# A change to a kernel

A Trainium2 kernel in raw Bass. Each change is traced through the code before it is run; then its result is given, and at the end why.

## The inputs

From the reference program:

~~~python
D_MODEL = 1024
BATCH = 1
SEQ = 256
DEPTH = 1
DEC_BATCH = 1
DEC_SEQ = 512
PAST_LEN = 128
POOL_WINDOWS = (2, 4, 8, 16)
N_POOL_GROUPS = 4
POOL_GROUP_DIM = D_MODEL // 8
POOL_DIM = N_POOL_GROUPS * POOL_GROUP_DIM
N_ATT_HEADS = 8
ATT_HEAD_DIM = D_MODEL // (2 * N_ATT_HEADS)
ATT_V_DIM = 2 * ATT_HEAD_DIM
ATT_DIM = N_ATT_HEADS * ATT_V_DIM
QKV_DIM = 3 * ATT_DIM
IN_DIM = POOL_DIM + QKV_DIM
ROPE_THETA = 10000.0
Q_BLOCK = 128
N_BRANCHES = 2
PEER_HEADS = 8
PEER_KEYS = 128
PEER_EXPERTS = PEER_KEYS * PEER_KEYS
PEER_TOPK = 16
PEER_KEY_DIM = 128
PEER_HALF = PEER_KEY_DIM // 2
TOKEN_CHUNK = 128
NORM_EPS = 1e-6
kernel_name = "hybrid_pool_diffattn_peer_encoder"
_drawn_inputs = setup_inputs
def setup_inputs(seed: int = 0) -> dict:
    key = jax.random.key(seed)
    ks = jax.random.split(key, 32)
    f32 = jnp.float32
    nrm = lambda k, shape, s: jax.random.normal(k, shape, dtype=f32) * s
    L, D = DEPTH, D_MODEL
    return {
        "x_prompt": nrm(ks[0], (BATCH, SEQ, D), 1.0),
        "x_sample": nrm(ks[1], (DEC_BATCH, DEC_SEQ, D), 1.0),
        "c_prompt": nrm(ks[2], (BATCH, D), 1.0),
        "c_sample": nrm(ks[3], (DEC_BATCH, D), 1.0),
        "w_ada": nrm(ks[4], (L, D, 6 * D), D ** -0.5),
        "b_ada": nrm(ks[5], (L, 6 * D), 0.02),
        "g_norm1": 1.0 + nrm(ks[6], (L, D), 0.02),
        "w_in": nrm(ks[7], (L, D, IN_DIM), D ** -0.5),
        "pool_w": nrm(ks[8], (L, N_POOL_GROUPS, POOL_GROUP_DIM, POOL_GROUP_DIM), POOL_GROUP_DIM ** -0.5),
        "pool_scale": 1.0 + nrm(ks[9], (L, POOL_DIM), 0.1),
        "w_pool_out": nrm(ks[10], (L, POOL_DIM, D), POOL_DIM ** -0.5),
        "lam_q1": nrm(ks[11], (L, ATT_HEAD_DIM), 0.1),
        "lam_k1": nrm(ks[12], (L, ATT_HEAD_DIM), 0.1),
        "lam_q2": nrm(ks[13], (L, ATT_HEAD_DIM), 0.1),
        "lam_k2": nrm(ks[14], (L, ATT_HEAD_DIM), 0.1),
        "g_sub": 1.0 + nrm(ks[15], (L, ATT_V_DIM), 0.02),
        "w_att_out": nrm(ks[16], (L, ATT_DIM, D), ATT_DIM ** -0.5),
        "w_gate": nrm(ks[17], (L, D, N_BRANCHES * D), D ** -0.5),
        "b_gate": nrm(ks[18], (L, N_BRANCHES * D), 0.02),
        "w_out": nrm(ks[19], (L, D, D), D ** -0.5),
        "g_norm2": 1.0 + nrm(ks[20], (L, D), 0.02),
        "w_peer_q": nrm(ks[21], (L, D, PEER_HEADS * PEER_KEY_DIM), D ** -0.5),
        "peer_keys": nrm(ks[22], (L, PEER_HEADS, 2, PEER_KEYS, PEER_HALF), PEER_HALF ** -0.5),
        "peer_u": nrm(ks[23], (L, PEER_EXPERTS, D), D ** -0.5),
        "peer_v": nrm(ks[24], (L, PEER_EXPERTS, D), PEER_HEADS ** -0.5),
        "g_final": 1.0 + nrm(ks[25], (D,), 0.02),
    }
def setup_inputs(seed=0):
    import zlib
    import numpy as np
    out = dict(_drawn_inputs(seed))
    spreads = {}
    factors = {'g_norm1': 3.728,
     'lam_k1': 3.525,
     'lam_q2': 3.7,
     'lam_k2': 4.762,
     'g_sub': 15.879,
     'b_gate': 7.79,
     'g_norm2': 9.541,
     'g_final': 7.405}
    for name, (base, spread) in spreads.items():
        noise = np.random.default_rng([zlib.crc32(name.encode()), seed]).standard_normal(out[name].shape)
        drawn = base * np.exp(spread * noise) if base else spread * noise
        out[name] = __import__('jax').numpy.asarray(drawn.astype(out[name].dtype))
    for name, factor in factors.items():
        out[name] = (out[name] * factor).astype(out[name].dtype)
    return out
~~~

## The kernel

This version passes the check below. Parts that the changes do not touch are left out, as marked.

~~~python
from contextlib import ExitStack
import numpy as np
import concourse.bass as bass
from concourse import mybir
F32 = mybir.dt.float32
F32R = mybir.dt.float32r
U32 = mybir.dt.uint32
ALU = mybir.AluOpType
ACT = mybir.ActivationFunctionType
AX = mybir.AxisListType
P = 128
D = 1024
KC = D // P
HEADS = 8
HALF = 64
TOPK = 16
SEQS = (256, 512)
# ... lines 18 to 27 left out
SEARCH_BODIES = 5
CROWDED = 29
# ... lines 30 to 46 left out
C_ID, C_ONE, C_ROT, C_IOTA, C_EDGE, C_N = 0, 128, 256, 384, 512, 512 + 4 * 16
V_G1, V_G2, V_BADA, V_BGATE, V_PSC, V_GSUB, V_LAM, V_N = 0, 8, 16, 64, 80, 84, 85, 85 + 4 * 64
def after(eng, sem, n):
    if isinstance(n, int) and n <= 0:
        return
    eng.wait_ge(sem, n)
def build(nc, consts, params, rope, keys, pool_w, g_final, x_t, weights, c_rows, table, rows_in, outs):
    with ExitStack() as ctx:
        def sb(name, shape, dt=F32):
            return ctx.enter_context(nc.sbuf_tensor(name, shape, dt))
        def sem(name):
            return ctx.enter_context(nc.semaphore(name))
# ... lines 59 to 61 left out
        x1_dram = scratch("x1_scratch", blocks, P, D)
        xg_dram = scratch("xg_scratch", 2, P, D)
        score_dram = scratch("score_scratch", blocks * HEADS, P, 2 * P)
        gt2_dram = scratch("gt2_scratch", 2, P, D)
# ... lines 66 to 69 left out
        iota = cst[:, C_IOTA:C_IOTA + P]
# ... lines 71 to 83 left out
        gsum = sb("gsum", [P, 16])
        pick_e, pick_g = sb("pick_e", [P, SLOTS], U32), sb("pick_g", [P, SLOTS])
        fin = sb("fin", [P, 16])
# ... lines 87 to 89 left out
        f_x1b, f_yb = sb("f_x1b", [P, 4, D]), sb("f_yb", [P, 4, D])
        trunk_memory = ExitStack()
        def trunk_sb(name, shape, dt=F32):
            return trunk_memory.enter_context(nc.sbuf_tensor(name, shape, dt))
# ... lines 94 to 139 left out
        place[0] = base_topk + KC * SMAX
        sc = lay(2, 4 * 2 * P)
        x1tok = lay(2, D)
        gt2row = lay(D)
# ... lines 144 to 155 stand in the diff
        hot1, hot2, hot2g = (hot_memory.enter_context(nc.sbuf_tensor(n, [P, 2, 4, P], F32))
                             for n in ("hot1", "hot2", "hot2g"))
        hot_memory.close()
        c_hi, c_lo = sb("c_hi", [P, 2, SMAX], F32R), sb("c_lo", [P, 2, SMAX], F32R)
# ... lines 160 to 162 left out
        late = whole(staged[:])[:, 0:5 * D].rearrange("p (x n) -> p x n", x=5)
        f_gf, f_gt2, f_x1a = late[:, 0, :], (late[:, 1, :], late[:, 2, :]), late[:, 3:5, :]
        dot, cf = small[:, 8:12], small[:, 12:16]
        sums, var = fin[:, 0:6], fin[:, 8:14]
        ps = ctx.enter_context(nc.psum_tensor("ps", [P, 8, 512], F32))
# ... lines 168 to 176 left out
        scaled, n_rounded, n_split = sem("scaled"), sem("n_rounded"), sem("n_split")
# ... lines 178 to 193 left out
        x1_turned, x1_copied, x1_stored = sem("x1_turned"), sem("x1_copied"), [sem("x1_stored0"), sem("x1_stored1")]
# ... lines 195 to 202 left out
        shifted, exped, sel_ready, sel_turned, sel_copied, expert_ready = (
            sem("shifted"), sem("exped"), sem("sel_ready"), sem("sel_turned"), sem("sel_copied"), sem("expert_ready"))
        hot1_ready, hot2_ready, hot2g_ready = sem("hot1_ready"), sem("hot2_ready"), sem("hot2g_ready")
        g_done, g_copied = sem("g_done"), sem("g_copied")
        picked = sem("picked")
        gates_stored = [sem("gates_stored0"), sem("gates_stored1")]
        raw_in = [sem("raw_in%d" % i) for i in range(4)]
        hi_ready, lo_ready, tile_done = sem("hi_ready"), sem("lo_ready"), sem("tile_done")
# ... lines 211 to 218 left out
        fin_in, x1b_in, y_ready, y_squared, y_var, y_rstd, y_final, y_stored = (
            sem("fin_in"), sem("x1b_in"), sem("y_ready"), sem("y_squared"), sem("y_var"),
# ... lines 221 to 223 left out
        def all_done(eng):
            n = phases[id(eng)] = phases.get(id(eng), 0) + 1
            eng.drain()
            eng.sem_inc(phase, 1)
# ... lines 228 to 233 left out
        def load_scores(eng, early, s):
            after(eng, score_free, s if early else s + 15)
            u, slot = (s, 0) if early else (s + 16, s % 2)
            eng.dma_start(score_in[:, slot].rearrange("p a n -> p (a n)"),
# ... lines 238 to 249 stand in the diff
            if k < 4 * CROWDED:
                return (k - 4 * SEARCH_BODIES,)
            return tuple(range(96 + 4 * (k - 4 * CROWDED), 100 + 4 * (k - 4 * CROWDED)))
        def search_of(k):
            if k < 4 * SEARCH_BODIES - 2:
                return k // 2, (0, 1) if k % 2 == 0 else (2, 3)
            if k < 4 * SEARCH_BODIES or k // 4 + 4 > 31:
# ... lines 257 to 262 left out
        qbase = [0, HEADS * SEQS[0] // P]
        tbase = [0, SEQS[0] // P]
        @block.sync
        def _(sp):
# ... lines 267 to 272 stand in the diff
                return weights[bass.ds(u, 1)].rearrange("a p n -> (a p) n")
            for u in range(ADA_RING):
                load_unit(weights[u], u)
            for g, S in enumerate(SEQS):
# ... lines 277 to 312 left out
                for tb in range(S // P):
                    sp.wait_ge(x1_copied, tbase[g] + tb + 1)
                    sp.dma_start(x1_dram[tbase[g] + tb], x1tok[:, tb % 2, :]).then_inc(x1_stored[tb % 2], 16)
                if g + 1 < len(SEQS):
                    sp.wait_ge(x1_copied, tbase[g] + S // P)
                    sp.wait_ge(scaled, 2 * KC)
# ... lines 319 to 321 left out
                sp.dma_start(gt2_dram[g], gt2row).then_inc(gt2_stored, 16)
                for h in range(HEADS):
                    sp.wait_ge(keyed_copied, 8 * g + h + 1)
                    dst = score_dram.rearrange("(t h) p n -> h p t n", h=HEADS)[h, :, tbase[g]:tbase[g] + S // P, :]
# ... lines 326 to 333 left out
                        sp.dma_start(xg_dram[x], xg_row[:, x, :]).then_inc(xg_stored, 16)
                for j in range(2):
                    sp.wait_ge(x1_stored[j], 16 * (tbase[g] + S // P) // 2)
                    sp.wait_ge(scores_stored[j], 64 * (g + 1))
# ... lines 338 to 348 stand in the diff
            def load_gates(i, half):
                after(sp, coef_ready, 4 * i - 4)
                src = gate_dram[:, :, bass.ds(4 * i, 4), :]
                sp.dma_start(gate_in[:, half].rearrange("p q j s -> p q (j s)"),
                             src.rearrange("q p j s -> p q (j s)")).then_inc(gate_loaded[half], 16)
            def load_act(i, t):
                after(sp, c_lo_ready, 4 * i + (t - 3))
# ... lines 356 to 363 stand in the diff
                sp.dma_start(x_tok[:, x, :], xg_dram[x]).then_inc(x_in, 16)
            for k in range(P):
                i, t = k // 4, k % 4
                load_tile(k + 4)
                if t == 0 and 0 < i < SEARCH_BODIES:
                    load_scores(sp, False, 2 * i + 1)
                if t == 2 and i < SEARCH_BODIES - 1:
                    load_scores(sp, False, 2 * i + 2)
                if t == 0 and SEARCH_BODIES <= i < 27:
                    load_scores(sp, False, i + 5)
                if k == P - 1:
# ... lines 375 to 391 stand in the diff
                    sp.wait_ge(lo_ready, K - 3)
                    sp.dma_start(raw[:, t, :], table[bass.ds(4 * i + (t + 4), 1), :, D:2 * D].rearrange("a p n -> (a p) n")
                                 ).then_inc(raw_in[t], 16)
                    load_act(i + 1, t)
# ... lines 396 to 406 stand in the diff
                for half in range(2):
                    i = 2 * ii + half
                    for t in range(4):
                        step(i, t, half)
# ... lines 411 to 416 stand in the diff
                sp.wait_ge(y_final, 3 + j)
                sp.dma_start(outs[1][0, j * P:(j + 1) * P, :], f_yb[:, j, :]).then_inc(y_stored, 16)
            sp.wait_ge(y_stored, 96)
        @block.tensor
        def _(pe):
            mm = nc.tensor.matmul
            pe.wait_ge(consts_in, 32)
            for g, S in enumerate(SEQS):
# ... lines 425 to 463 left out
                after(pe, keyed_copied, 8 * g)
# ... lines 465 to 494 left out
                def head(h, par_, do_proj, do_att):
# ... lines 496 to 522 left out
                    def project(x, i, bank, free_sem=None, free_n=0, part=(0, 1)):
                        after(pe, free_sem, free_n)
# ... lines 525 to 676 left out
                pe.wait_ge(x1_copied, tbase[g] + B)
# ... lines 678 to 719 left out
            def score(k, t):
                pe.wait_ge(lo_ready, k + 1)
# ... lines 722 to 727 left out
            def combine(k, t, start=False, stop=False):
                pe.wait_ge(lo_ready, k + (P + 1))
# ... lines 730 to 743 left out
            def gate_step(s, parity, taken):
                pe.wait_ge(sel_copied, taken)
                pe.wait_ge(hot1_ready, s + 1)
                pe.wait_ge(hot2g_ready, s + 1)
# ... lines 748 to 751 left out
                last.then_inc(g_done, 1)
# ... lines 753 to 792 left out
        def _(act):
            A = nc.scalar.activation
            act.wait_ge(consts_in, 32)
            act.wait_ge(c_in, 16)
            for x in range(2):
                A(sigm[:, 4 * x:4 * x + 4], c_row[:, 4 * x:4 * x + 4], ACT.Sigmoid).then_inc(c_sigmoid, 1)
            act.wait_ge(lam_dot, 1)
            A(small[:, 2:4], small[:, 0:2], ACT.Exp).then_inc(lam_exp, 1)
            for g, S in enumerate(SEQS):
                B = S // P
                nsq = 2 * KC * g
                def squares(n0):
                    for c in range(KC):
                        if c >= 2:
                            act.wait_ge(sq_summed, n0 + c - 1)
                        A(sq[:, c % 2, 0:S], hbuf[:, c, 0:S], ACT.Square).then_inc(sq_ready, 1)
# ... lines 809 to 811 left out
                if g == 0:
                    act.wait_ge(var_ready, 1)
                    A(rstd[:, 0:S], rstd[:, 0:S], ACT.Sqrt).then_inc(rstd_ready, 1)
# ... lines 815 to 818 left out
                if g:
                    act.wait_ge(var_ready, 2 * g + 1)
                    A(rstd[:, 0:S], rstd[:, 0:S], ACT.Sqrt).then_inc(rstd_ready, 1)
                def shift(n, dst, c):
                    act.wait_ge(scaled, KC * (2 * g + n) + c + 1)
# ... lines 824 to 826 left out
                def split_weights(j, u, i, later=0):
                    act.wait_ge(unit_in[u % 2], 16 * later + 16 * (u // 2 + 1))
                    o = (u % 2) * UNIT + i * TILE
                    nc.scalar.copy(w_hi[:, j, :], ring[:, o:o + TILE]).then_inc(w_hi_ready, 1)
                if g == 0:
                    for c in range(KC):
                        act.wait_ge(scaled, c + 1)
                        A(n_plain[c], hbuf[:, c, 0:S], ACT.Identity, bias=mod[:, c, 0:1]).then_inc(n_shifted, 1)
# ... lines 835 to 838 left out
                for c in range(4):
                    act.wait_ge(p_done, 4 * g + c + 1)
                    nc.scalar.copy(pbuf[:, c, PAD:PAD + S], ps[:, c % 2, 0:S]).then_inc(p_copied, 1)
# ... lines 842 to 845 left out
                def root_variance(x):
                    half = ovar[:, x * HEADS // 2:(x + 1) * HEADS // 2, 0:S]
                    act.wait_ge(o_var, 8 * g + (x + 1) * HEADS // 2)
                    A(half, half, ACT.Sqrt).then_inc(o_rstd, 1)
# ... lines 850 to 856 left out
                def head(h, par_, do_proj, do_att):
# ... lines 858 to 862 left out
                    def expo(j):
# ... lines 864 to 866 left out
                        for m in range(2):
                            last = A(expd[:, pe_, m, 0:S], score_bank(j, m), ACT.Exp,
                                     bias=small[:, 4 + 2 * pe_ + m:5 + 2 * pe_ + m], scale=HALF ** -0.5,
# ... lines 870 to 877 left out
                    def raw_out(x, i, bank):
                        act.wait_ge(proj[x], hg + 1)
                        if x == "v":
                            after(act, v_turned, hg)
                            nc.scalar.copy(vh[:, 0, 0:S], ps[:, bank, 0:S]).then_inc(vt_copied, 1)
                        else:
                            after(act, roped[x], hg)
                            nc.scalar.copy(qkraw[:, i, 0:S], ps[:, bank, 0:S]).then_inc(copied[x], 1)
                    def mix_out(c):
                        act.wait_ge(mix_done, 4 * g + c + 1)
                        A(pdif[:, c, 0:S], ps[:, 7, 0:S], ACT.Copy,
                          scale=par[:, V_PSC + c:V_PSC + c + 1]).then_inc(mix_copied, 1)
# ... lines 890 to 902 left out
                    if do_att:
# ... lines 904 to 910 left out
                        nc.scalar.copy(vh[:, 1, 0:S], ps[:, 7 - 2 * two, 0:S]).then_inc(copied["v"], 1)
# ... lines 912 to 950 left out
                    if do_att:
                        act.wait_ge(pv_done, hg)
                        after(act, o_summed, hg - 1)
                        A(sq[:, 0, 0:S], ps[:, 1, 0:S], ACT.Square).then_inc(o_squared, 1)
# ... lines 955 to 957 left out
                        nc.scalar.copy(dst, ps[:, 1, 0:S]).then_inc(o_copied, 1)
# ... lines 959 to 975 left out
                def round_z(c):
                    act.wait_ge(z_ready, 8 * g + c + 1)
                    nc.scalar.copy(n_hi[:, c, 0:S], zbuf[:, c, 0:S]).then_inc(z_rounded, 1)
                for c in range(KC):
# ... lines 980 to 988 left out
                    for m in range(2):
                        last = A(expd[:, c % 2, m, 0:S], ps[:, zbanks[c % 2][m], 0:S], ACT.Sigmoid,
                                 bias=par[:, V_BGATE + 8 * m + c:V_BGATE + 8 * m + c + 1])
# ... lines 992 to 1005 left out
                def x1_out(t):
                    act.wait_ge(x1_turned, tbase[g] + t + 1)
                    if t >= 2:
                        act.wait_ge(x1_stored[t % 2], 16 * ((tbase[g] + t) // 2))
                    nc.scalar.copy(x1tok[:, t % 2, :].rearrange("p (a n) -> p a n", a=2),
                                   ps[:, 6:8, :]).then_inc(x1_copied, 1)
                act.wait_ge(var_ready, 2 * g + 2)
                A(rstd[:, 0:S], rstd[:, 0:S], ACT.Sqrt).then_inc(rstd_ready, 1)
                for c in range(KC + g):
# ... lines 1015 to 1018 left out
                    if g and c:
                        act.wait_ge(norm_done, KC * g + c)
                        nc.scalar.copy(n_hi[:, c - 1, 0:S], obuf[:, c - 1, 0:S]).then_inc(h2_rounded, 1)
                act.wait_ge(gt2_done, g + 1)
                nc.scalar.copy(gt2row.rearrange("p (a n) -> p a n", a=2), ps[:, 6:8, :]).then_inc(gt2_copied, 1)
                for h in range(HEADS + 1):
                    if h < HEADS:
# ... lines 1026 to 1028 left out
                        nc.scalar.copy(qh[:, h % 2, 0:S], ps[:, h % 2, 0:S]).then_inc(pq_copied, 1)
                        if g and h < HEADS - 3:
                            late_weights(KC + 3 + h)
                    if g == 0 and h in (4, 6):
                        x = h // 2 - 2
                        act.wait_ge(xg_turned, x + 1)
                        nc.scalar.copy(xg_row[:, x, :].rearrange("p (a n) -> p a n", a=2), ps[:, 6:8, :]
                                       ).then_inc(xg_copied, 1)
                    if h:
# ... lines 1038 to 1042 left out
                        nc.scalar.copy(sc[:, m % 2, 0:2 * S].rearrange("p (a n) -> p a n", n=512),
                                       ps[:, bank:bank + S // 256, :]).then_inc(keyed_copied, 1)
            copy = nc.scalar.copy
            def split_tile(i, t):
                after(act, raw_in[t % 4], 16 * i + 16 * (t // 4 + 1))
                after(act, tile_done, 4 * i + (t - 1))
                copy(t_hi[:, t % 2, :], raw[:, t % 4, :]).then_inc(hi_ready, 1)
            def gelu(k):
                act.wait_ge(tile_done, k + 1)
                after(act, act_stored[k % 4], 16 * (k // 4))
                A(act_out[:, k % 4, :], ps[:, k % 2, :], ACT.Gelu).then_inc(gelu_done, 1)
            def split_coef(k, t):
                act.wait_ge(coef_ready, k + 1)
# ... lines 1056 to 1066 stand in the diff
                if s % 8 == 0 and Q >= 2:
                    act.wait_ge(gates_stored[Q % 2], 16 * (Q // 2))
                act.wait_ge(g_done, s + 1)
                copy(staged[:, Q % 2, :, col:col + 4],
# ... lines 1071 to 1074 left out
            def exp_block(b0, nb, n):
                act.wait_ge(shifted, n)
                v = sel[:, 2, b0 * P:(b0 + nb) * P]
                A(v, v, ACT.Exp).then_inc(exped, 1)
# ... lines 1079 to 1086 stand in the diff
                A(dot[:, t:t + 1], dot[:, t:t + 1], ACT.Gelu)
                act.drain()
                A(cf[:, t:t + 1], dot[:, t:t + 1], ACT.Copy, scale=pick_g[:, bass.ds(j, 1)]).then_inc(cf_ready, 1)
            exp_block(0, 2, 1)
            all_done(act)
            split_tile(0, 0)
            for k in range(P):
                stage, t = (k // 4 - SEARCH_BODIES) // 8 + 1, k % 4
# ... lines 1095 to 1100 stand in the diff
                    scale_hot(s)
                    if s:
# ... lines 1103 to 1111 stand in the diff
            gelu(P - 1)
            split_coef(0, 0)
            def square(x, src):
                act.wait_ge(y_ready, x + 1)
                A(f_x1a[:, x, :] if x < 2 else f_x1b[:, x - 2, :], src, ACT.Square, accum_out=sums[:, x:x + 1]).then_inc(y_squared, 1)
            def root(x):
                act.wait_ge(y_var, x + 1)
                A(var[:, x:x + 1], var[:, x:x + 1], ACT.Sqrt).then_inc(y_rstd, 1)
            def turn(i, t, static=None, last=False):
                if not (last and t == 3):
                    split_tile(32 + i, t + 1)
                    split_coef(4 * i + (t + 1), t + 1)
                for j in (slots_of(static) if static is not None else (4 * i + (P + t),)):
                    gathered(j - 1, (j - 1) % 4 if static is not None else (t + 3) % 4)
# ... lines 1126 to 1134 stand in the diff
                    turn(i, t)
            for t in range(4):
                turn(31, t, last=True)
            gathered(SLOTS - 1, 3)
# ... lines 1139 to 1149 left out
        def _(dve):
            V = nc.vector
            tt, ts, stt = V.tensor_tensor, V.tensor_scalar, V.scalar_tensor_tensor
            iota16 = iota[:, 0:TOPK]
# ... lines 1154 to 1166 left out
            def search(early, s, col, part):
# ... lines 1168 to 1178 left out
                elif part == 2:
                    tt(cand[:, 0], best[:, 0, :].unsqueeze(2).broadcast_to(square),
                       best[:, 1, :].unsqueeze(1).broadcast_to(square), ALU.add)
# ... lines 1182 to 1189 left out
                else:
                    V.tensor_copy(sel[:, 2, bass.ds(col, TOPK)], pair[:])
                    tt(cand[:].rearrange("p x a b -> p (x a) b"),
                       jf[:].rearrange("p x a -> p (x a)").unsqueeze(2).broadcast_to((P, 2 * TOPK, TOPK)),
# ... lines 1194 to 1250 left out
            for u in range(ADA_RING):
# ... lines 1252 to 1254 left out
                dve.sem_inc(ada_done, 1)
            for x, home in enumerate((ovar, obuf)):
# ... lines 1257 to 1264 left out
                dve.sem_inc(ada_done, 1)
# ... lines 1266 to 1268 left out
            for g, S in enumerate(SEQS):
# ... lines 1270 to 1275 left out
                def norm(n, dst):
                    if g or n:
                        dve.wait_ge(sq_summed, nsq + KC * (n + 1))
                        inverse(rstd[:, 0:S], ps[:, 2, 0:S], D).then_inc(var_ready, 1)
                    dve.wait_ge(rstd_ready, 2 * g + n + 1)
                    for d in range(KC + 2 * max(1 - n, g)):
                        if d < KC:
                            stt(out=dst[:, d, 0:S], in0=hbuf[:, d, 0:S], scalar=scl[:, g, n, d:d + 1],
                                in1=rstd[:, 0:S], op0=ALU.mult, op1=ALU.mult).then_inc(scaled, 1)
                        if n == 0 and g and d >= 2:
                            c = d - 2
                            dve.wait_ge(n_rounded, KC * g + c + 1)
                            stt(out=n_lo[:, c, 0:S], in0=hbuf[:, c, 0:S], scalar=mod[:, c, g:g + 1],
                                in1=n_hi[:, c, 0:S].bitcast(F32), op0=ALU.add, op1=ALU.subtract).then_inc(n_split, 1)
# ... lines 1290 to 1297 left out
                if g == 0:
                    silu(1)
                    for c in range(KC):
                        dve.wait_ge(n_rounded, c + 1)
                        stt(out=n_lo[:, c, 0:S], in0=hbuf[:, c, 0:S], scalar=mod[:, c, 0:1],
                            in1=n_hi[:, c, 0:S].bitcast(F32), op0=ALU.add, op1=ALU.subtract).then_inc(n_split, 1)
# ... lines 1304 to 1308 left out
                def head(h, par_, do_proj, do_att):
# ... lines 1310 to 1332 left out
                    def rope_(x, i):
# ... lines 1334 to 1340 left out
                        tt(dst, dst, rtmp[:, 0:S], ALU.add).then_inc(roped[x], 1)
# ... lines 1342 to 1383 left out
                def branches(c, j):
# ... lines 1385 to 1390 left out
                    tt(z, z, att, ALU.add).then_inc(z_ready, 1)
# ... lines 1392 to 1408 left out
                def split_z(c):
                    dve.wait_ge(z_rounded, c + 1)
                    tt(n_lo[:, c, 0:S], zbuf[:, c, 0:S], n_hi[:, c, 0:S].bitcast(F32), ALU.subtract
# ... lines 1412 to 1445 left out
            four = (P, 4, P)
            def hot_keys(s):
                j = s % 2
# ... lines 1449 to 1457 stand in the diff
            def coefficient(i, t, half):
                dve.wait_ge(act_loaded[t % 4], 16 * i + 16)
                dve.wait_ge(gate_loaded[half], 16 * (i // 2) + 16)
                c = act_in[:, t % 4, :].rearrange("p (q s) -> p q s", q=QUARTERS)
                tt(c, c, gate_in[:, half, :, t % 4, :], ALU.mult).then_inc(coef_ready, 1)
            def split_coef(k, t):
                dve.wait_ge(c_hi_ready, k + 1)
                tt(c_lo[:, t % 2, :], act_in[:, t % 4, :], c_hi[:, t % 2, :].bitcast(F32),
                   ALU.subtract).then_inc(c_lo_ready, 1)
            def shift_block(b0, nb):
# ... lines 1468 to 1471 left out
                tt(v, v, gsum[:, 0:h].unsqueeze(2).broadcast_to((P, h, TOPK)), ALU.subtract).then_inc(shifted, 1)
            def norm_block(b0, nb, n, out, done):
# ... lines 1474 to 1480 left out
                tt(out.rearrange("p (h k) -> p h k", k=TOPK), v, gsum[:, 0:h].unsqueeze(2).broadcast_to((P, h, TOPK)),
                   ALU.mult).then_inc(done, 1)
            def row_dot(j, t, x):
                dve.wait_ge(row_in[t], 16 * (j // 4) + 16 if isinstance(j, int) else j)
                V.tensor_tensor_reduce(out=rows[:, t, 0:D], in0=rows[:, t, 0:D], in1=x_tok[:, x, :], scale=1.0, scalar=0.0,
                                       op0=ALU.mult, op1=ALU.add, accum_out=dot[:, t:t + 1]).then_inc(dotted, 1)
            def row_add(j, t, x, opens=False):
                dve.wait_ge(cf_ready, j + 1)
                if opens:
                    ts(g_acc[:, x, :], rows[:, t, D:2 * D], cf[:, t:t + 1], None, ALU.mult).then_inc(row_used, 1)
                else:
                    stt(out=g_acc[:, x, :], in0=rows[:, t, D:2 * D], scalar=cf[:, t:t + 1], in1=g_acc[:, x, :],
# ... lines 1493 to 1497 left out
            all_done(dve)
            def use_slot(j):
                row_dot(j, j % 4, j // P)
# ... lines 1501 to 1506 stand in the diff
                if block is not None and t == 0:
# ... lines 1508 to 1513 stand in the diff
                    use_slot(j)
                m, parts = search_of(k)
                for part in parts:
                    search(False, m, P * (m // 8 % 2) + 16 * (m % 8), part)
                if block is not None and t == 2:
                    half = block % 2
                    norm_block(half, 1, block, sel[:, 2, half * P:(half + 1) * P], sel_ready)
            coefficient(0, 0, 0)
# ... lines 1522 to 1528 stand in the diff
            def scale(x, y):
                dve.wait_ge(y_rstd, x + 1)
                stt(out=y, in0=y, scalar=var[:, x:x + 1], in1=f_gf, op0=ALU.mult, op1=ALU.mult).then_inc(y_final, 1)
            def finish_gathered(x):
                y = g_acc[:, x, :]
                dve.wait_ge(fin_in, 80)
                dve.drain()
                tt(y, y, f_gt2[0], ALU.mult)
                dve.drain()
                tt(y, y, f_x1a[:, x, :], ALU.add).then_inc(y_ready, 1)
            def turn(i, t, half, static=None, last=False):
                if static is not None:
                    slots = slots_of(static)
                    use_slot(slots[0])
                else:
                    dve.wait_ge(row_in[t], 16 * i + 16 * (P // 4 + 1))
                    V.tensor_tensor_reduce(out=rows[:, t, 0:D], in0=rows[:, t, 0:D], in1=x_tok[:, 1, :], scale=1.0,
                                           scalar=0.0, op0=ALU.mult, op1=ALU.add, accum_out=dot[:, t:t + 1]
                                           ).then_inc(dotted, 1)
                if not (last and t == 3):
                    split_coef(4 * i + (t + 1), t + 1)
                    dve.wait_ge(hi_ready, 4 * i + (P + t + 2))
                    tt(t_lo[:, (t + 1) % 2, :], raw[:, (t + 1) % 4, :], t_hi[:, (t + 1) % 2, :].bitcast(F32),
                       ALU.subtract).then_inc(lo_ready, 1)
# ... lines 1553 to 1555 left out
                if not (last and t >= 2):
                    over = t >= 2
                    if over:
                        dve.wait_ge(act_loaded[t - 2], 16 * i + 32)
                        dve.wait_ge(gate_loaded[1 - half], (8 * (i - half) + 16) if half == 0 else 8 * (i - 1) + 32)
                    else:
                        dve.wait_ge(act_loaded[t + 2], 16 * i + 16)
                        dve.wait_ge(gate_loaded[half], 8 * (i - half) + 16)
                    c = act_in[:, (t + 2) % 4, :].rearrange("p (q s) -> p q s", q=QUARTERS)
                    tt(c, c, gate_in[:, 1 - half if over else half, :, (t + 2) % 4, :], ALU.mult).then_inc(coef_ready, 1)
                if static is None:
                    dve.drain()
                    row_add(4 * i + (P + t - 1), (t + 3) % 4, 1)
# ... lines 1569 to 1579 stand in the diff
                    for t in range(4):
                        turn(2 * ii + half, t, half)
            for i in (30, 31):
                for t in range(4):
# ... lines 1584 to 1587 left out
            dve.wait_ge(x1b_in, 64)
            def merge(j):
                dve.wait_ge(last_done, j + 1)
                y = f_yb[:, j, :]
                tt(y.rearrange("p (a n) -> p a n", a=2), ps[:, bank_of(j):bank_of(j) + 2, :],
                   f_gt2[1].rearrange("p (a n) -> p a n", a=2), ALU.mult)
                dve.drain()
                tt(y, y, f_x1b[:, j, :], ALU.add).then_inc(y_ready, 1)
            invert(1)
            scale(1, g_acc[:, 1, :])
# ... lines 1598 to 1601 left out
            scale(2, f_yb[:, 0, :])
            invert(3)
            merge(3)
            scale(3, f_yb[:, 1, :])
            invert(4)
            scale(4, f_yb[:, 2, :])
            invert(5)
            scale(5, f_yb[:, 3, :])
        @block.gpsimd
        def _(pool):
            G = nc.gpsimd
            for g, S in enumerate(SEQS):
                L = S + 2 * PAD
                def lower(n, j, u, i):
                    pool.wait_ge(w_hi_ready, n + (SPLIT_TILES * g + 1))
                    o = (u % 2) * UNIT + i * TILE
                    G.tensor_tensor(w_lo[:, j, :], ring[:, o:o + TILE], w_hi[:, j, :].bitcast(F32), ALU.subtract
                                    ).then_inc(w_lo_ready, 1)
                def window(c, w):
                    pool.wait_ge(p_copied, 4 * g + c + 1)
                    src, lo = pbuf[:, c, :], 0
                    for n in range(c + 1):
# ... lines 1624 to 1627 left out
                        G.tensor_tensor(dst[:, lo:L - lo], src[:, lo - back:L - lo - back],
# ... lines 1629 to 1632 left out
                    G.tensor_scalar(mean, mean, 1.0 / w, None, ALU.mult)
                    pool.drain()
                    G.tensor_tensor(mean[:, 0:PAD], mean[:, 0:PAD], edge[:, c, 0:PAD], ALU.mult)
                    G.tensor_tensor(mean[:, S - PAD:S], mean[:, S - PAD:S], edge[:, c, PAD:2 * PAD], ALU.mult)
                    pool.drain()
                    G.tensor_tensor(pdif[:, c, 0:S], mean, pbuf[:, c, PAD:PAD + S], ALU.subtract).then_inc(pool_diff, 1)
# ... lines 1639 to 1642 left out
                for c in range(4):
                    if g:
                        lower(c, 1 + c % 2, b, c)
                    if c == 1:
                        if g:
                            all_done(pool)
                        G.memset(pbuf[:, :, 0:PAD], 0.0)
                        G.memset(pbuf[:, :, PAD + S:L], 0.0)
# ... lines 1651 to 1664 left out
                        for x in range(1 + c % 2):
                            load_scores(pool, True, 3 * (c // 2 - 1) + 1 + c % 2 + x)
            for t in range(2 * KC):
                lower(LATE + t, t % 3, ubase[1] + 17 + t // 4, t % 4)
# ... lines 1669 to 1690 stand in the diff
def shape_constants():
    c = np.zeros((P, C_N), np.float32)
    c[:, C_ID:C_ID + P] = np.eye(P)
    c[:, C_ONE:C_ONE + P] = 1
# ... lines 1695 to 1709 left out
def kernel(**inputs):
# ... lines 1711 to 1733 left out
    def cols(v):
        return v.reshape(-1, P).T
    params = np.zeros((P, V_N), f)
    for at, v in ((V_G1, a["g_norm1"]), (V_G2, a["g_norm2"]), (V_BADA, a["b_ada"]), (V_BGATE, a["b_gate"]),
                  (V_PSC, a["pool_scale"]), (V_GSUB, a["g_sub"])):
        c = cols(v[0])
# ... lines 1740 to 1747 left out
    eu = a["peer_u"][0].reshape(P, P, KC, P).transpose(1, 3, 2, 0).reshape(P, P, D)
    ev = a["peer_v"][0].reshape(P, P, D).transpose(1, 0, 2)
# ... lines 1750 to 1765 left out
~~~

## The check

Each version is built for the chip and then run in the instruction-level simulator with its race detector on. The run must end, and the outputs must be finite and agree with the reference within bounds. A version can fail by a data race, a semaphore race, a deadlock, NaN or inf, wrong values, a read of memory that it has not written, or a refusal by the build. The simulator fills memory that was never written with NaN and refuses most reads of bytes that still belong to an earlier tile.

## Change 1, to the kernel above

~~~diff
--- before.py
+++ after.py
@@ -144,12 +144,12 @@
         diag = lay(KC, P)
         xg_row = lay(2, D)
         trunk_memory.close()
-        raw = sb("raw", [P, 4, D])
         t_hi, t_lo = sb("t_hi", [P, 2, D], F32R), sb("t_lo", [P, 2, D], F32R)
         act_out, act_in = sb("act_out", [P, 4, SMAX]), sb("act_in", [P, 4, SMAX])
+        raw = sb("raw", [P, 4, D])
         gate_in = sb("gate_in", [P, 2, QUARTERS, 4, STAGE])
         staged = sb("staged", [P, 2, P, STAGE])
-        sel_t = sb("sel_t", [P, 3, 2 * P])
+        sel_t, sel_n = sb("sel_t", [P, 3, 2 * P]), sb("sel_n", [P, 2, 2 * P])
         rows = sb("rows", [P, 4, 2 * D])
         x_tok, g_acc = sb("x_tok", [P, 2, D]), sb("g_acc", [P, 2, D])
         hot_memory = ExitStack()
@@ -238,12 +238,17 @@
                           score_dram[bass.ds(u, 1)].rearrange("a p n -> (a p) n")
                           ).then_inc(score_loaded[0 if early else 1 + slot], 16)
         def slots_of(k):
-            if k < 4 * SEARCH_BODIES:
+            if k < 16 or P - 4 <= k < P:
                 return ()
             if k < 4 * CROWDED:
-                return (k - 4 * SEARCH_BODIES,)
-            j = 96 + 2 * (k - 4 * CROWDED)
-            return (j, j + 1) if k < P + 8 else (k,)
+                return (k - 16,)
+            if k < P - 4:
+                j = 100 + 2 * (k - 4 * CROWDED)
+                return (j, j + 1)
+            if k < P + 4:
+                return (k - 12,)
+            j = 120 + 2 * (k - P - 4)
+            return (j, j + 1) if k < P + 16 else (k,)
         def steps_of(k):
             if k < 4 * SEARCH_BODIES or k >= P - 4:
                 return ()
@@ -267,6 +272,10 @@
             sp.dma_start(par[:], params).then_inc(consts_in, 16)
             sp.dma_start(cst[:], consts).then_inc(consts_in, 16)
             sp.dma_start(c_row, c_rows).then_inc(c_in, 16)
+            def load_tile(K):
+                after(sp, lo_ready, K - 3)
+                n = K // P
+                sp.dma_start(raw[:, K % 4, :], table[K % P, :, n * D:(n + 1) * D]).then_inc(raw_in[K % 4], 16)
             def load_unit(u, half):
                 sp.dma_start(ring[:, half * UNIT:(half + 1) * UNIT], u).then_inc(unit_in[half], 16)
             def weight_unit(u):
@@ -338,11 +347,12 @@
                 sp.wait_ge(gt2_stored, 16 * (g + 1))
                 if g == 0:
                     sp.wait_ge(xg_stored, 32)
+                else:
+                    sp.wait_ge(scaled, 4 * KC)
+                    sp.wait_ge(x1_copied, tbase[g] + S // P)
+                    for k in range(4):
+                        load_tile(k)
             all_done(sp)
-            def load_tile(K):
-                after(sp, lo_ready, K - 3)
-                n = K // P
-                sp.dma_start(raw[:, K % 4, :], table[K % P, :, n * D:(n + 1) * D]).then_inc(raw_in[K % 4], 16)
             def store_act(k):
                 sp.wait_ge(gelu_done, k + 1)
                 sp.dma_start(act_dram[k], act_out[:, k % 4, :]).then_inc(act_stored[k % 4], 16)
@@ -356,8 +366,6 @@
                 after(sp, act_stored[t], 16 * i + 16)
                 sp.dma_start(act_in[:, t, :], act_dram[bass.ds(4 * i + t, 1)].rearrange("a p n -> (a p) n")
                              ).then_inc(act_loaded[t], 16)
-            for k in range(4):
-                load_tile(k)
             for x in range(2):
                 load_scores(sp, False, x)
             for x in range(2):
@@ -375,17 +383,12 @@
                     for half in range(2):
                         sp.wait_ge(gates_stored[half], 16 * QUARTERS // 2)
                     load_gates(0, 0)
-                    load_act(0, 0)
+                if k == P // 2:
+                    for t in range(4):
+                        load_act(0, t)
                 if k:
                     store_act(k - 1)
             store_act(P - 1)
-            load_gates(1, 1)
-            for t in range(1, 4):
-                load_act(0, t)
-            sp.dma_start(f_gf, g_final).then_inc(fin_in, 16)
-            for x in range(2):
-                sp.dma_start(f_gt2[x], gt2_dram[x]).then_inc(fin_in, 16)
-                sp.dma_start(f_x1a[:, x, :], x1_dram[x]).then_inc(fin_in, 16)
             def step(i, t, half, last=False):
                 if not last:
                     K = 4 * i + (P + 4 + t)
@@ -396,11 +399,15 @@
             for i in range(4):
                 for t in range(4):
                     step(i, t, i % 2)
+                    if i == 0 and t == 0:
+                        load_gates(1, 1)
                 load_gates(i + 2, i % 2)
                 if i == 0:
-                    for j in range(4):
-                        sp.dma_start(f_x1b[:, j, :], x1_dram[2 + j]).then_inc(x1b_in, 16)
-                if i == 2:
+                    sp.dma_start(f_gf, g_final).then_inc(fin_in, 16)
+                    for x in range(2):
+                        sp.dma_start(f_gt2[x], gt2_dram[x]).then_inc(fin_in, 16)
+                        sp.dma_start(f_x1a[:, x, :], x1_dram[x]).then_inc(fin_in, 16)
+                if i == 3:
                     sp.wait_ge(y_final, 1)
                     sp.dma_start(outs[0][0, 0:P, :], g_acc[:, 0, :]).then_inc(y_stored, 16)
             with sp.Fori(2, 15) as ii:
@@ -411,6 +418,8 @@
                     load_gates(i + 2, half)
             for t in range(4):
                 step(30, t, 0)
+            for j in range(4):
+                sp.dma_start(f_x1b[:, j, :], x1_dram[2 + j]).then_inc(x1b_in, 16)
             sp.wait_ge(y_final, 2)
             sp.dma_start(outs[0][0, P:2 * P, :], g_acc[:, 1, :]).then_inc(y_stored, 16)
             for j in range(4):
@@ -1056,11 +1065,22 @@
                 act.wait_ge(tile_done, k + (P - 1))
                 copy(c_hi[:, t % 2, :], act_in[:, t % 4, :]).then_inc(c_hi_ready, 1)
             def scale_hot(s):
-                act.wait_ge(hot2_ready, s + 1)
+                col = P * ((s // 32) % 2) + 4 * (s % 32)
+                if s >= 96:
+                    act.wait_ge(hot2_ready, s - 95)
+                    act.wait_ge(g_done, s - 1)
+                    for x in range(4):
+                        last = A(hot2g[:, s % 2, x, :], hot2[:, s % 2, x, :], ACT.Copy,
+                                 scale=sel_t[:, 2, col + x:col + x + 1])
+                    last.then_inc(hot2g_ready, 1)
+                    return
+                for x in range(4):
+                    A(hot2[:, s % 2, x, :], iota, ACT.Abs, bias=sel_n[:, 0, col + x:col + x + 1])
+                act.drain()
                 after(act, g_done, s - 1)
-                col = P * ((s // 32) % 2) + 4 * (s % 32)
                 for x in range(4):
-                    last = A(hot2g[:, s % 2, x, :], hot2[:, s % 2, x, :], ACT.Copy, scale=sel_t[:, 2, col + x:col + x + 1])
+                    last = A(hot2g[:, s % 2, x, :], hot2[:, s % 2, x, :], ACT.Relu,
+                             bias=sel_t[:, 2, col + x:col + x + 1], scale=sel_n[:, 1, col + x:col + x + 1])
                 last.then_inc(hot2g_ready, 1)
             def copy_gates(s):
                 Q, col = s // 8, 4 * (s % 8)
@@ -1079,8 +1099,11 @@
             def take_block(stage):
                 act.wait_ge(sel_turned, stage)
                 half = (stage + 1) % 2
-                copy(sel_t[:, :, half * P:(half + 1) * P], ps[:, 2, 0:3 * P].rearrange("p (x n) -> p x n", x=3)
-                     ).then_inc(sel_copied, 1)
+                copy(sel_t[:, :, half * P:(half + 1) * P], ps[:, 2, 0:3 * P].rearrange("p (x n) -> p x n", x=3))
+                A(sel_n[:, :, half * P:(half + 1) * P], ps[:, 2, P:3 * P].rearrange("p (x n) -> p x n", x=2), ACT.Copy,
+                  scale=-1.0)
+                act.drain()
+                act.sem_inc(sel_copied, 1)
             def gathered(j, t):
                 act.wait_ge(dotted, j + 1)
                 after(act, row_used, j - 3)
@@ -1095,6 +1118,9 @@
                 if t == 0 and (k // 4 - SEARCH_BODIES) % 8 == 0 and stage:
                     take_block(stage)
                 split_tile(k // 4, t + 1)
+                for j in slots_of(k)[:1]:
+                    if j:
+                        gathered(j - 1, (j - 1) % 4)
                 if k:
                     gelu(k - 1)
                 for s in steps_of(k):
@@ -1103,9 +1129,8 @@
                         copy_gates(s - 1)
                 if k == P - 4:
                     copy_gates(STEPS - 1)
-                for j in slots_of(k):
-                    if j:
-                        gathered(j - 1, (j - 1) % 4)
+                for j in slots_of(k)[1:]:
+                    gathered(j - 1, (j - 1) % 4)
                 if t == 1 and (k // 4 + 1 - SEARCH_BODIES) % 8 == 0:
                     b = (k // 4 + 1 - SEARCH_BODIES) // 8 + 2
                     exp_block(b % 2, 1, b)
@@ -1126,9 +1151,9 @@
             for i in range(4):
                 for t in range(4):
                     turn(i, t, static=P + 4 * i + t)
-                    if (i, t) == (1, 2):
+                    if (i, t) == (2, 2):
                         square(0, g_acc[:, 0, :])
-                    if (i, t) == (2, 0):
+                    if (i, t) == (3, 0):
                         root(0)
             with act.Fori(4, 31) as i:
                 for t in range(4):
@@ -1449,9 +1474,10 @@
                 half = (s // 32) % 2
                 cols = slice(P * half + 4 * (s % 32), P * half + 4 * (s % 32) + 4)
                 dve.wait_ge(sel_copied, s // 32 + 1)
-                after(dve, hot2g_ready, s - 1)
-                tt(hot2[:, j], sel_t[:, 1, cols].unsqueeze(2).broadcast_to(four), iota.unsqueeze(1).broadcast_to(four),
-                   ALU.is_equal).then_inc(hot2_ready, 1)
+                if s >= 96:
+                    dve.wait_ge(hot2g_ready, s - 1)
+                    tt(hot2[:, j], sel_t[:, 1, cols].unsqueeze(2).broadcast_to(four),
+                       iota.unsqueeze(1).broadcast_to(four), ALU.is_equal).then_inc(hot2_ready, 1)
                 after(dve, g_done, s - 1)
                 tt(hot1[:, j], sel_t[:, 0, cols].unsqueeze(2).broadcast_to(four), iota.unsqueeze(1).broadcast_to(four),
                    ALU.is_equal).then_inc(hot1_ready, 1)
@@ -1501,6 +1527,10 @@
                 if j:
                     dve.drain()
                     row_add(j - 1, (j - 1) % 4, (j - 1) // P, opens=(j - 1) % P == 0)
+            def lower_tile(K):
+                dve.wait_ge(hi_ready, K + 1)
+                tt(t_lo[:, K % 2, :], raw[:, K % 4, :], t_hi[:, K % 2, :].bitcast(F32), ALU.subtract).then_inc(lo_ready, 1)
+            lower_tile(0)
             for k in range(P):
                 i, t = k // 4, k % 4
                 block = (i + 1 - SEARCH_BODIES) // 8 + 2 if (i + 1 - SEARCH_BODIES) % 8 == 0 else None
@@ -1508,6 +1538,7 @@
                     shift_block(block % 2, 1)
                 for s in steps_of(k):
                     hot_keys(s)
+                lower_tile(k + 1)
                 for j in slots_of(k):
                     if j == 0:
                         dve.wait_ge(x_in, 32)
@@ -1522,7 +1553,6 @@
             coefficient(0, 1, 0)
             dve.wait_ge(g_done, STEPS)
             split_coef(0, 0)
-            dve.wait_ge(lo_ready, P + 1)
             def invert(x):
                 dve.wait_ge(y_squared, x + 1)
                 inverse(var[:, x:x + 1], sums[:, x:x + 1], D).then_inc(y_var, 1)
@@ -1569,11 +1599,11 @@
             for i in range(4):
                 for t in range(4):
                     turn(i, t, i % 2, static=P + 4 * i + t)
-                    if (i, t) == (1, 1):
+                    if (i, t) == (2, 1):
                         finish_gathered(0)
-                    if (i, t) == (1, 3):
+                    if (i, t) == (2, 3):
                         invert(0)
-                    if (i, t) == (2, 1):
+                    if (i, t) == (3, 1):
                         scale(0, g_acc[:, 0, :])
             with dve.Fori(2, 15) as ii:
                 for half in range(2):
@@ -1669,22 +1699,15 @@
                 if t in SCORES_AT:
                     load_scores(pool, True, Z_SEARCHES + SCORES_AT.index(t))
             all_done(pool)
-            def lower_tile(K, t):
-                pool.wait_ge(hi_ready, K + 1)
-                G.tensor_tensor(t_lo[:, t % 2, :], raw[:, t % 4, :], t_hi[:, t % 2, :].bitcast(F32), ALU.subtract
-                                ).then_inc(lo_ready, 1)
             def gather(j):
                 after(pool, row_used, j - 3)
                 G.indirect_dma_start(rows[:, j % 4, :], None, rows_in,
                                      bass.IndirectOffsetOnAxis(ap=pick_e[:, j:j + 1], axis=0)
                                      ).then_inc(row_in[j % 4], 16)
-            lower_tile(0, 0)
             pool.wait_ge(expert_ready, 1)
             for j in range(AHEAD):
                 gather(j)
             for k in range(2 * P):
-                if k < P:
-                    lower_tile(k + 1, k + 1)
                 for j in slots_of(k):
                     if j + AHEAD < SLOTS:
                         gather(j + AHEAD)
~~~

### Trace

1. Hunks in order.
 - Layout: `raw` moves behind `t_hi, t_lo, act_out, act_in`; `sel_n` [P,2,256] is new, 2 KiB.
 - `slots_of` is rescheduled.
 - SP: `load_tile` is defined early; tiles 0..3 load before `all_done(sp)`; `load_act(0,t)` moves to k=64; `load_gates(1,1)`, the `fin_in` loads, the first output store and the `f_x1b` loads move later.
 - ACT: `scale_hot` builds hot2/hot2g by Abs and Relu for s<96; `take_block` also writes `sel_n`, then drains and does `sem_inc`; the first `gathered` moves ahead of `gelu`; `square(0)` and `root(0)` move later.
 - DVE: hot2 only for s>=96; `lower_tile` arrives from GpSimd; the `lo_ready` P+1 wait goes; finish, invert and scale of block 0 move one body later.
 - GpSimd: `lower_tile` goes.

2. Slot coverage. k=16..115 gives 0..99. k=116..123 gives 100,101 up to 114,115. k=124..127 gives none. k=128..131 gives 116..119. k=132..143 gives 120,121 up to 142,143. At k=144 the slot is 144, and the dynamic loop starts at i=4 with `4 * i + (P + t)` = 144. All 256 appear once, in order.

3. Can the early `raw` loads hit live trunk bytes? `t_hi`/`t_lo` take 16 KiB and `act_out`/`act_in` 16 KiB, so `raw` covers bytes 32..48 KiB of the released region. The tensors laid there are in left-out lines. Before the loads SP has waited `scores_stored` 64*(g+1), `gt2_stored`, `x1_stored`, `scaled` 4*KC = 32 and `x1_copied` 6. The score stores follow `keyed_copied` of all heads, so the query projections are over. `hbuf` is last read by the second norm (its 32nd `scaled`) and by the x1 transposes behind `x1_copied`. Both named waits match an overlay on `hbuf`, 8*512*4 = 16 KiB. No printed later user of trunk memory remains. `load_tile(k)` for k<4 has `lo_ready` target at most 0, so it does not block.

4. Lowering on DVE. For tile K: `dve.wait_ge(hi_ready, K + 1)`; ACT's `split_tile` waits `tile_done` K-1, so PE has finished tile K-2, the last reader of `t_lo[K%2]`. `raw[K%4]` is reloaded only at `lo_ready` K+1 for tile K+4. Last trip k=127 lowers tile 128 and makes `lo_ready` 129; `split_tile(31,4)` waits `raw_in[0]` 16*31+32 = 528, the 33rd load. The first turn lowers 129 with `hi_ready` 130 = P+t+2. The removed wait P+1 is now DVE's own increment, so nothing is lost.

5. Does DVE lowering behind `hot_keys` close a cycle? Take k=116, steps 96..99, slots (100,101).
 - ACT does `split_tile` for 117 (needs tile 115), then `gathered(99)`, whose dot was issued in DVE trip 115, then `gelu(115)`, then `scale_hot(96)`.
 - DVE `hot_keys(98)` needs `hot2g_ready` 97 and `g_done` 97: ACT's step 96 and PE's step 96.
 - PE step 96 needs nothing from DVE's `lower_tile(117)` unless PE scores 117 first. ACT makes the hi part of 118 only after `copy_gates(98)`.
 - PE scoring 116 uses lowering from DVE trip 115.
 The PE loop body is left out; a PE order of score k then steps of k is consistent with every printed wait. After lowering, `use_slot(100)` needs `cf_ready` 100 from the early `gathered(99)`, and `use_slot(101)` needs `gathered(100)` at the end of ACT's trip, which waits only for `dotted` 101. That closes.

6. Abs/Relu values. `sel_n` index 0 is minus row 1 (the second key), index 1 minus row 2 (the gate). Abs gives |iota - key|. Relu gives relu(g - g*|d|): g at d=0, exactly 0 at |d|=1, and 0 beyond, provided g>=0. Gates come from Exp then a normalising multiply, so they are positive. Keys are integers that `is_equal` already relied on. Each operand is [P,128] with a [P,1] bias or scale, legal on ScalarE.

7. Same-engine hazards on ACT. The Trainium skill's VectorE page warns that an accumulator output used as the next op's ScalarE scale reads stale without synchronisation. Here `take_block` drains before `act.sem_inc(sel_copied, 1)` and `act.drain()` sits between Abs and Relu. Overwriting a `sel_t` half at stage 3 (k=84) comes after DVE reads for s<=31, ordered by `hot1_ready`, PE, `g_done` and `copy_gates`.

8. Hand-over of hot2 at s=96. DVE waits `hot2g_ready` 95, which counts steps 0..94, so Relu of step 94 has read half 0. At s=97 it waits 96. ACT waits `hot2_ready` s-95 = 1 for s=96. `hot1` remains guarded by `g_done` s-1, and PE never reads hot2. For s<96, Abs precedes the `g_done` wait, but hot2's only reader is ACT itself, and the `act.drain()` of step s-1 stands between the Relu of step s-2 and this Abs.

9. `c_hi`/`c_lo` overlay the hot buffers. ACT's first `split_coef` follows `copy_gates(127)`, which waits `g_done` 128; DVE waits `g_done` STEPS. Is hot2 free for `c_lo`? Step 127's hot2g feeds PE, so yes.

10. Moved SP loads. `load_act(0,t)` at k=64 waits `act_stored[t]` 16; a second store into that lane requires the first complete, through `gelu`. `load_gates(1,1)` follows `step(0,0)`, which needs `lo_ready` 129 and `c_lo_ready` 1, both before DVE's first need at turn (0,2). The `fin_in` loads into `staged` remain after the `gates_stored` waits at k=127 and precede DVE's 80 wait at (2,1). The `f_x1b` loads come after step 30, and DVE reaches `x1b_in` only after its turns.

11. Block 0 ending. Slot 127 is at k=135; its `row_add` runs in `use_slot(128)`, turn (2,0). `finish_gathered(0)` at (2,1) follows. ACT squares at (2,2), DVE inverts at (2,3), ACT roots at (3,0), DVE scales at (3,1), SP stores after body 3. No waits cross.

12. GpSimd now only gathers. `gather` still waits `row_used` j-3, and `row_add(j-4)` needs only earlier rows. `pick_g` is read by ACT after `dotted`, later in DVE order than the block norms. Space grows by 2 KiB, and the total cannot be formed from the printed lines.

13. Forecast: no fault is found. The riskiest access is the early DMA into `raw` over trunk bytes, closed by `sp.wait_ge(scaled, 4 * KC)` with the `x1_copied` wait; the residual doubts are the hidden layout and the PE loop. A pass is expected.

Verdict before the run: it passes the check (chance of passing: 77 in 100).

### Result

The version passed the check. It also gave the right result on a Trainium2 chip.

## Why change 1 passed

A near version deadlocked:

~~~text
DeadlockException: Deadlock detected!
simulate(): machine quiescent with 7 timeline(s) still parked — deadlock:
  Core 0: ACT waits for DVE, DVE waits for ACT.
  The program has branches, so an instruction said to be still to come may never run.
  Core 0: ACT is stuck at I-9046 (EventSemaphore, just before kernel.py:1110): dotted (Sem227) is 100 and must be >= 101. DVE I-16471 (ISA, kernel.py:1509) would add 1, but comes 7 instructions after I-13977, where DVE is stuck; 59 more instructions would add to it.
[cut]
~~~

From that version to this one:

~~~diff
--- before.py
+++ after.py
@@ -1119,5 +1119,5 @@
                     take_block(stage)
                 split_tile(k // 4, t + 1)
-                for j in slots_of(k):
+                for j in slots_of(k)[:1]:
                     if j:
                         gathered(j - 1, (j - 1) % 4)
@@ -1130,4 +1130,6 @@
                 if k == P - 4:
                     copy_gates(STEPS - 1)
+                for j in slots_of(k)[1:]:
+                    gathered(j - 1, (j - 1) % 4)
                 if t == 1 and (k // 4 + 1 - SEARCH_BODIES) % 8 == 0:
                     b = (k // 4 + 1 - SEARCH_BODIES) // 8 + 2
~~~

The tightest place is ACT's trip k=116, the first with four gate steps (96 to 99) and two slots, (100, 101). DVE runs `hot_keys(s)` for all four steps before `use_slot(100)`. `hot_keys(98)` has `dve.wait_ge(hot2g_ready, s - 1)`, that is 97, which only ACT's `scale_hot(96)` can supply.

The change puts only `slots_of(k)[:1]` ahead of the steps. That is `gathered(99)`, whose dot DVE issued in trip 115. `gathered(100)` stands in `slots_of(k)[1:]`, after all the steps, so ACT reaches `scale_hot(96)` without needing DVE's trip-116 dot.

The near version ran both calls first. Its message shows ACT parked with `dotted` at 100 and 101 needed, which is exactly `gathered(100)`'s `dotted` wait of j + 1. The missing increment is DVE's dot for slot 100, 7 instructions behind where DVE is stuck. The message says DVE waits for ACT but does not name the semaphore; the `hot2g_ready` 97 wait in `hot_keys(98)` is the likely one. In trips 16 to 115 there is a single slot, so the split changes nothing there.

The rule comes from the code and the message: each engine takes its waits in program order, so an ACT wait on a DVE result must not precede the ACT work on which DVE's path to that result depends.

The trace in hindsight. The forecast was right. Step 5 decided it: it followed k=116 and put `gathered(99)` before the steps and `gathered(100)` after them. It did not say that moving both would close the cycle.

Two phrases are false. Step 5: `gathered(100)` "waits only for `dotted` 101"; it also has `after(act, row_used, j - 3)`, 97, met by `row_add(96)` in DVE trip 113. Step 12: `row_add(j-4)` "needs only earlier rows"; it also needs ACT through `dve.wait_ge(cf_ready, j + 1)`.

Step 3's overlay on `hbuf`, step 5's PE order and step 8's claim that PE does not read hot2 rest on left-out lines. The pass shows that no fault arose there on the simulated run; the chip's right result is separate evidence.

To carry over. When a wait on another engine's result is moved earlier in a loop trip, check the first trip that handles several items: each moved wait must be met by work that does not itself wait for what the moving engine does later in that trip.
